# A change to a kernel

A Trainium2 kernel in raw Bass. Each change is traced through the code before it is run; then its result is given, and at the end why.

## The inputs

From the reference program:

~~~python
D_MODEL = 1024
BATCH = 1
SEQ = 256
DEPTH = 2
POOL_GROUPS = 4
POOL_GROUP_DIM = 128
POOL_WIDTH = POOL_GROUPS * POOL_GROUP_DIM
POOL_WINDOWS = (2, 4, 8, 16)
LRU_HEADS = 10
LRU_HEAD_DIM = 128
LRU_WIDTH = LRU_HEADS * LRU_HEAD_DIM
CONV_WIDTH = 4
LRU_C = 8.0
D_FF = 2816
EPS = 1e-6
IN_WIDTH = POOL_WIDTH + 2 * LRU_WIDTH + 2 * D_MODEL
GRID_W = 64
CTX_LEN = 256
N_MIXERS = 2
RMS_EPS = 1e-6
RW_HEAD = 64
RW_WIDTH = D_MODEL
RW_HEADS = RW_WIDTH // RW_HEAD
W_LORA = 64
A_LORA = 64
RW_IN_COLS = 4 * RW_WIDTH + 2 * (W_LORA + A_LORA)
RW_MIX_COLS = 3 * RW_WIDTH + 2 * (W_LORA + A_LORA)
GN_EPS = 64e-5
DA_HEADS = 8
DA_HEAD = 64
DA_VHEAD = 2 * DA_HEAD
DA_QW = DA_HEADS * 2 * DA_HEAD
DA_VW = DA_HEADS * DA_VHEAD
DA_GW = DA_VW
DA_IN_COLS = 2 * DA_QW + DA_VW + DA_GW
SUBLN_EPS = 1e-5
ROPE_THETA = 10000.0
ROPE_FREQS = DA_HEAD // 4
Q_BLOCK = 128
N_A = (DEPTH + 1) // 2
N_B = DEPTH // 2
_drawn_inputs = setup_inputs
def setup_inputs(seed=0):
    out = dict(first_inputs(seed))
    for name, value in second_inputs(seed + 1).items():
        if name != "x":
            out[name + "_2"] = value
    return out
def setup_inputs(seed=0):
    import zlib
    import numpy as np
    out = dict(_drawn_inputs(seed))
    spreads = {}
    factors = {'norm_ffn1': 4.375,
     'norm_mix': 3.768,
     'pool_b': 6.376,
     'conv_b': 3.109,
     'lru_b_a': 8.0,
     'lru_b_x': 8.0,
     'norm_ffn2': 5.512,
     'final_norm': 2.673,
     'norm_g_2': 6.323,
     'rw_w2_2': 64.0,
     'rw_a0_2': 6.805,
     'rw_a2_2': 7.511,
     'rw_ka_2': 2.861,
     'rw_gn_g_2': 64.0,
     'rw_gn_b_2': 64.0,
     'da_qn_2': 64.0,
     'da_kn_2': 64.0,
     'da_lam_2': 5.321,
     'da_subln_2': 64.0,
     'rw_kk_2': 8.0}
    for name, (base, spread) in spreads.items():
        noise = np.random.default_rng([zlib.crc32(name.encode()), seed]).standard_normal(out[name].shape)
        drawn = base * np.exp(spread * noise) if base else spread * noise
        out[name] = jnp.asarray(drawn.astype(out[name].dtype))
    for name, factor in factors.items():
        out[name] = (out[name] * factor).astype(out[name].dtype)
    return out
~~~

## The kernel

This version passes the check below. Parts that the changes do not touch are left out, as marked.

~~~python
import math
import numpy as np
import concourse.bass as bass
from concourse import mybir
F32 = mybir.dt.float32
ALU = mybir.AluOpType
ACT = mybir.ActivationFunctionType
AX_X = mybir.AxisListType.X
P = 128
D = 1024
DC = D // P
T = 256
EPS = 1e-6
LAYERS = 2
# ... lines 15 to 22 left out
SLOT_TILES = 16
RING = 5
BANKS = 8
def slots_of(tiles):
    return -(-tiles // (SLOT_TILES * RING)) * RING
MIXER_TILES = (PG + 2 * LH + 2 * DC) * DC + 2 * LH + PG + PG * DC + LH * DC + DC * DC
MIXER_PAD = -MIXER_TILES % SLOT_TILES
FIRST_TILES = 2 * 3 * FC * DC + MIXER_TILES + MIXER_PAD
FIRST_SLOTS = -(-LAYERS * FIRST_TILES // SLOT_TILES)
# ... lines 32 to 39 left out
HEAD = 64
PAIRS = D // (2 * HEAD)
# ... lines 42 to 44 left out
DECAY = math.exp(-0.5)
CHUNK = 64
STEPS = T2 // CHUNK
LEVELS = 6
GROUPS = STEPS // 2
TURNS = PAIRS * GROUPS
# ... lines 51 to 54 left out
ROPE_FREQS = HEAD // 4
# ... lines 56 to 58 left out
SCALE = HEAD ** -0.5
P2, NP2 = columns(("norm_g", 2 * DC), ("ada_b", 2 * 3 * DC), ("mu", 3 * DC + 2), ("w0", 2 * DC), ("a0", 2 * DC),
                  ("kk", DC), ("ka", DC), ("rk", DC), ("gn_g", DC), ("gn_b", DC), ("qn", 1), ("kn", 1), ("subln", 1))
MOD_CHUNKS = 4
# ... lines 63 to 65 left out
SECOND_A_SLOTS, SECOND_B_SLOTS = SECOND_A_TILES // SLOT_TILES, SECOND_B_TILES // SLOT_TILES
LOADS_BEFORE_A = FIRST_SLOTS
SECOND_A_FROM = FIRST_SLOTS % RING
# ... lines 69 to 71 left out
RING_AT_REST = RING + LOADS_BEFORE_B
def part_left(ring_slot):
    return RING + LOADS_BEFORE_A + ring_slot - SECOND_A_FROM + 1
FIRST_PAIR_PARTS_LEFT = part_left(SECOND_A_FROM + SECOND_A_SLOTS - 3)
LAST_PART_LEFT = part_left(SECOND_A_FROM + SECOND_A_SLOTS - 5)
def landed_before(ring_part):
    return len(range(ring_part, LOADS_BEFORE_B, RING)) - (ring_part < RING_SHIFT)
def constants():
    t = np.arange(T)
    inv = np.stack([1.0 / np.minimum(t + 1, w) for w in WINDOWS])
    i = np.arange(CHUNK)
    table = {
        "inv_count": np.broadcast_to(inv.reshape(1, -1), (P, PG * T)),
        "identity": np.eye(P),
        "same_head": np.kron(np.eye(2), np.ones((HEAD, HEAD))),
        "minus_earlier": np.tile(-1.0 * (i[:, None] < i[None, :]), (2, 1)),
        "one": np.tile(np.eye(CHUNK), (2, 1)),
# ... lines 89 to 98 left out
    f = np.arange(HEAD)
# ... lines 100 to 102 left out
    turn = np.zeros((HEAD, HEAD))
    for m in range(HEAD):
# ... lines 105 to 133 left out
class Order:
    def __init__(self, after=None, follow=None, **lanes):
# ... lines 136 to 144 left out
    def add(self, name, by, lane="main"):
        self.lane_place[name] = lane, len(self.in_lane[lane])
        self.in_lane[lane].append(name)
        self.count[by] += 1
        self.taken_by[name] = by, self.count[by]
        self.place[name] = len(self.names)
        self.names.append(name)
    def take_earlier(self, name, passed):
        by, n = self.taken_by[name]
        self.taken_by[name] = by, n - len(passed)
        for one in passed:
            by, n = self.taken_by[one]
            self.taken_by[one] = by, n + 1
# ... lines 158 to 162 left out
    def taken(self, name):
        by, n = self.taken_by[name]
        return self.taken0[by] + n
# ... lines 166 to 190 left out
def first_order():
    o = Order()
    def feed_forward(lay, ffn, f):
# ... lines 194 to 202 left out
        for i, units in enumerate(DOWN_PLAN):
# ... lines 204 to 236 left out
    for i, bank in enumerate((3, 4, 1, 2, 0, 6, 7, 5)):
# ... lines 238 to 240 left out
RKV_UNITS = 3 * DC // 2
KK_AFTER = {DC // 2 + 1 + i: (2 * i, 2 * i + 1) for i in range(PAIRS // 2)}
FINAL_AFTER = 1
UNIT_BANKS = ("p16", "p7", "p23", "p45")
def second_a_order():
    o = Order(FIRST, follow={"late": "main", "side": "main"}, main=(0, 1, 2, 5, 6, 7), late=(), side=())
    o.add(("x", "mean_square"), "act")
    for m in (4 * DC, 4 * DC + 1):
        o.add(("rw_in", m), "act")
    for u in range(RKV_UNITS):
        for bank in UNIT_BANKS:
            o.add(("rkv", u, bank), "dve")
        if u == FINAL_AFTER:
            o.add(("final", "mean_square"), "act")
        for n in KK_AFTER.get(u, ()):
            o.add(("kk_sums", n), "act")
    left = [o.bank(name) for name in o.in_lane["main"]]
# ... lines 258 to 268 stand in the diff
SECOND_A = second_a_order()
PLACES = ("bk_turned", "middle", "v_turned", "kv", "end")
def scan_tiles(q, place):
    pair, g = divmod(q, GROUPS)
    inside, ahead, behind = 0 <= pair < PAIRS, pair + 1 < PAIRS, pair >= 1
    if place in ("bk_turned", "v_turned", "kv"):
        return [(place, q, "act")] if inside else []
    names = []
    if place == "middle":
        if q == 0:
            names += [("w", 1, 0, "act"), ("w", 1, 1, "act")]
        if g == 0 and ahead:
            names += [("kk_norm", pair + 1, "dve")]
        if g == 1 and inside:
# ... lines 283 to 285 left out
    if place == "end":
# ... lines 287 to 292 left out
        if g == 3 and pair + 2 < PAIRS:
            names += [("w", pair + 2, 0, "act"), ("w", pair + 2, 1, "act")]
    return names
def scan_order():
    o = Order(SECOND_A, main=(6, 7))
    for q in range((PAIRS + 1) * GROUPS):
# ... lines 299 to 305 left out
def second_b_order():
# ... lines 307 to 311 left out
    for i, item in enumerate(ITEMS):
# ... lines 313 to 344 left out
    for i in range(1, HALVES):
        behind = [("probs_turned", i - 1)] + ([("v_turned", i // 2)] if i % 2 == 0 else [])
        for name in behind:
            o.take_earlier(name, [("scores", i, 0), ("scores", i, 1)])
    return o
SECOND_B = second_b_order()
class Semaphores:
    def __init__(self, nc):
        new = nc.alloc_semaphore
        self.first_half_landed = new("first_half_landed")
        self.slot_landed = [new(f"slot_landed_{r}") for r in range(RING)]
        self.bank_full = new("bank_full")
        self.slot_used = new("slot_used")
# ... lines 358 to 362 left out
        self.act_taken = new("act_taken")
# ... lines 364 to 406 left out
        self.mixed = new("mixed")
        self.lora_zeroed = new("lora_zeroed")
        self.lora_in = new("lora_in")
        self.kk_squared = new("kk_squared")
        self.kk_rooted = new("kk_rooted")
# ... lines 412 to 414 left out
        self.kk_inverse = new("kk_inverse")
# ... lines 416 to 479 left out
class PeStream:
# ... lines 481 to 488 left out
    def wait_for_slot(self, slot):
        self.pe.wait_ge(self.s.slot_landed[slot % RING], (self.landed(slot % RING) + slot // RING + 1) * 16)
# ... lines 491 to 498 left out
    def product(self, name, moving, n=T, ready=None, out=None, last=True, amid=None):
        out = self.bank(name, n) if out is None else out
        for kc, rhs in enumerate(moving):
# ... lines 502 to 512 left out
            elif self.to_release:
                mm.then_inc(self.s.slot_used, self.to_release)
# ... lines 515 to 531 left out
    def finish(self, slots):
# ... lines 533 to 536 left out
        if left:
            self.pe.drain().then_inc(self.s.slot_used, left)
        self.to_release = 0
def build(nc, weights, ada_in, x_in, p1_in, lam_in, const_in, ctx_in, p2_in, c_in, lora_in, lam_vec_in, out):
# ... lines 541 to 560 left out
    eps = keep.take(6)
# ... lines 562 to 598 left out
    lora_of = second.take(2, 2, T2)
# ... lines 600 to 639 left out
    lora_lo = second.take(2, T2)
    restart = second.take(T2)
    scratch = second.take(T2)
    tmp = second.take(T2)
    kk_root = second.take(PAIRS, 4, 2)
# ... lines 645 to 692 left out
    def direction(n, d, eng, tt, ts, link, t_):
# ... lines 694 to 696 left out
        eng.wait_ge(s.slot_used, RING_AT_REST if n else FIRST_PAIR_PARTS_LEFT)
# ... lines 698 to 710 left out
        tt(blocks(bk_[:, :, CHUNK:]), t4, w4, ALU.mult).then_inc(done, 1)
# ... lines 712 to 718 left out
    with nc.Block() as block:
        @block.sync
        def _(sp):
            for dst, src in ((x, x_in), (p1, p1_in)):
                sp.dma_start(dst, src).then_inc(s.loaded, 16)
            for i in range(LOADS_BEFORE_B):
                r = i % RING
                sp.wait_ge(s.slot_used, i + 1)
# ... lines 727 to 732 left out
            sp.wait_ge(s.slot_used, RING_AT_REST)
            for i in range(SECOND_B_SLOTS):
# ... lines 735 to 737 left out
                elif i == 1:
                    sp.wait_ge(s.os_full, STEPS * (PAIRS - 1))
                elif i == 2:
                    sp.wait_ge(s.act_taken, SCAN.taken(("bk_turned", TURNS - 1)))
                elif i == 3:
                    sp.wait_ge(s.os_full, STEPS * PAIRS)
                elif i == 4:
                    sp.wait_ge(s.act_taken, SCAN.taken(("v_turned", TURNS - 1)))
                else:
                    sp.wait_ge(s.slot_used, RING + LOADS_BEFORE_B + i - RING + 1)
# ... lines 748 to 753 left out
        def _(pe):
            st = PeStream(nc, pe, ring, psum, s)
            pe.sem_inc(s.slot_used, RING)
# ... lines 757 to 770 left out
            for lay in range(LAYERS):
                xgs = [xg[:, kc, :] for kc in range(DC)]
                def up(ffn, f, i):
# ... lines 774 to 780 left out
                    def block(bank, n, left, kind, right):
                        last = bank.shape[1] // P - 1
                        for pair in range(DC // 2):
                            mm = nc.tensor.matmul(bank[:, n * P:(n + 1) * P], left[:, kind, pair, :], right[:, pair, :],
                                                  start=(n == 0 and pair == 0), stop=(n == last and pair == DC // 2 - 1))
                            if st.to_release:
                                mm.then_inc(s.slot_used, st.to_release)
# ... lines 788 to 816 left out
                def down(ffn, f):
                    out_ = {}
                    for i, units in enumerate(DOWN_PLAN):
# ... lines 820 to 830 left out
                        for unit, pairs in units:
                            for bank, products in (("first", first), ("second", second)):
# ... lines 833 to 835 left out
                                for n, (left, kind, right) in enumerate(products):
                                    for place, pair in pairs:
# ... lines 838 to 842 left out
                                        if st.to_release:
                                            mm.then_inc(s.slot_used, st.to_release)
# ... lines 845 to 903 left out
            lora_banks = [st.bank(("rw_in", m), T2) for m in loras]
            for c in range(2):
                st.k = at
                for i in range(2):
                    for kc in range(DC):
# ... lines 909 to 913 left out
                        mm = nc.tensor.matmul(lora_banks[i][:, c * T:(c + 1) * T], ring[:, slot % RING, tile_ * P:(tile_ + 1) * P],
# ... lines 915 to 924 left out
            def rw_in(m):
                st.product(("rw_in", m), [h2[:, kc, :] for kc in range(DC)], n=T2)
            def rkv_unit(u):
# ... lines 928 to 930 left out
                w = ring[:, slot % RING, :].rearrange("p (w q c) -> p w q c", w=4, q=QUADS)
                sum_ = sums_a[u % 2]
                t1, t2, t4, t3 = h_forms
                def block(out_, n, left, kind, right, closes):
                    for pair in range(DC // 2):
                        mm = nc.tensor.matmul(out_[:, n * T:(n + 1) * T], left[:, kind, pair, :], right[:, pair, :],
                                              start=(n == 0 and pair == 0), stop=(closes and pair == DC // 2 - 1))
                        if st.to_release:
                            mm.then_inc(s.slot_used, st.to_release)
# ... lines 940 to 959 left out
            st.all_banks_empty(SECOND_A)
            for u in range(RKV_UNITS):
# ... lines 962 to 966 left out
                for n in KK_AFTER.get(u, ()):
                    pe.wait_ge(s.kk_squared, n + 1)
                    token_sums(st.bank(("kk_sums", n), 8), kk_scratch[n % 2])
            same_head, identity = c_view("same_head"), c_view("identity")
            halves = (slice(0, HEAD), slice(HEAD, P))
            mm_ = nc.tensor.matmul
            stack_at = [psum[:, bank, :].rearrange("p (u t) -> p u t", u=4) for bank in STACK_BANKS]
            ps_u = [psum[0:CHUNK, bank, at:at + P].rearrange("p (u t) -> p u t", u=2) for bank, at in U_BANKS]
# ... lines 975 to 979 left out
            def first_gram(q):
# ... lines 981 to 988 left out
                for u in range(4):
                    jj, d = divmod(u, 2)
                    for h in range(2):
                        alpha = ar[halves[h], b, d, 2 * g + jj, 0:CHUNK]
                        beta = bk[halves[h], b, d, 2 * g + jj, 0:CHUNK]
# ... lines 994 to 1014 left out
            def turned_v(q):
# ... lines 1016 to 1019 left out
                for u in range(4):
                    jj, d = divmod(u, 2)
                    at = (2 * g + jj) * CHUNK
                    if d == 0:
                        at += (2 * DC + pair) * T2 - CHUNK
                        src = flat_v[:, at:at + 2 * CHUNK]
                    else:
                        src = v_rev[:, pair % 2, at:at + 2 * CHUNK]
# ... lines 1028 to 1050 left out
            def spread(out_, values):
                for c in range(4):
                    for h in range(2):
                        mm = mm_(out_[halves[h], c * P:(c + 1) * P], values[:, c, h:h + 1].to_broadcast([P, HEAD]), identity,
                                 start=True, stop=True)
                return mm
            def low_rank(out_, kind, n, d):
                i, rows = 0 if kind == "w" else 1, halves[d]
                return mm_(out_, lora_w[rows, i, n, :], lora_of[rows, i, d, :], start=True, stop=True)
            def side(q, place):
                for name in scan_tiles(q, place):
# ... lines 1062 to 1064 left out
                    if kind == "kv":
                        pe.wait_ge(s.gram_taken, q + 1)
                        pe.wait_ge(s.act_taken, SCAN.taken(("v_turned", q)))
                        for u in range(4):
                            jj, d = divmod(u, 2)
                            for h in range(2):
                                mm = mm_(out_[halves[h], u * HEAD:(u + 1) * HEAD], gram_at(q % 2, jj, d, h)[HEAD:P, 0:CHUNK],
                                         uv[HEAD:P, q % 2, u, h * HEAD:(h + 1) * HEAD], start=True, stop=True)
                    elif kind == "kk_norm":
                        mm = spread(out_, kk_root[:, n, :, :])
# ... lines 1075 to 1090 left out
            def state_product(k):
# ... lines 1092 to 1096 left out
                for d in range(2):
                    for h in range(2):
                        mm = mm_(ps_z[halves[h], d, :], ar[halves[h], pair % 2, d, 2 * g + jj, 0:CHUNK],
                                 s_state[halves[h], d, :], start=True, stop=True)
                mm.then_inc(s.z_full, 1)
            def solve(k):
# ... lines 1103 to 1106 left out
                for d in range(2):
                    for h in range(2):
                        mm = mm_(ps_u[h][:, d, :], y_done[halves[h], q % 2, 2 * jj + d, :],
                                 z_buf[halves[h], 0, d * HEAD:(d + 1) * HEAD], start=True, stop=True)
                mm.then_inc(s.u_full, 1)
            def out_and_state(k):
# ... lines 1113 to 1116 left out
                for d in range(2):
                    for h in range(2):
                        mm_(ps_o[halves[h], d, :], s_state[halves[h], d, :], ar[halves[h], pair % 2, d, 2 * g + jj, CHUNK:],
                            start=True, stop=False)
                for d in range(2):
                    for h in range(2):
                        mm_(ps_o[halves[h], d, :], uv[:, par, 2 * jj + d, h * HEAD:(h + 1) * HEAD],
                            gram_at(par, jj, d, h)[:, CHUNK:], start=False, stop=True)
                for d in range(2):
                    for h in range(2):
                        cols = slice(h * HEAD, (h + 1) * HEAD)
# ... lines 1128 to 1140 stand in the diff
                rw_in(m)
            first_gram(0)
            rw_in(4 * DC - 2)
            lower_product(0, 1)
            last_gate = st.bank(("rw_in", 4 * DC - 1), T2)
            for kc in range(DC):
                if kc == DC // 2:
                    next_inverse(0, 1)
                mm = st.piece(last_gate, h2[:, kc, :], kc == 0, kc == DC - 1)
            mm.then_inc(s.bank_full, 1)
            lower_product(0, 2)
# ... lines 1152 to 1157 left out
            for q in range(TURNS):
# ... lines 1159 to 1172 left out
                side(q, "middle")
# ... lines 1174 to 1185 left out
                side(q, "kv")
# ... lines 1187 to 1192 left out
                side(q, "end")
# ... lines 1194 to 1196 left out
            def rw_out(pieces):
                for kc, m in pieces:
                    pe.wait_ge(s.y_ready, kc + 1)
                    mm = sb.piece(psum[:, SECOND_B.bank(("rw_out", m)), :], gate[:, kc, :], kc == 0, False)
                    if sb.to_release:
                        mm.then_inc(s.slot_used, sb.to_release)
# ... lines 1203 to 1219 left out
            side(TURNS + 1, "end")
            some(4, pieces)
            side(TURNS + 2, "end")
            some(4, pieces)
            side(TURNS + 3, "middle")
            some(6, pieces)
            pe.wait_ge(s.dve_taken, SCAN.taken(("o_norm", PAIRS - 1)))
            pe.wait_ge(s.act_taken, SCAN.taken(("o_var", PAIRS - 1)))
# ... lines 1228 to 1258 left out
            for c in range(2):
                sb.k = at
                for h in range(2):
                    for kc in range(DC):
# ... lines 1263 to 1267 left out
                        mm = mm_(first_banks[h][:, c * T:(c + 1) * T], ring[:, slot % RING, i * P:(i + 1) * P],
# ... lines 1269 to 1274 left out
            for i, (kind, h) in enumerate(ITEMS):
# ... lines 1276 to 1281 left out
            def half_of_v(h, half):
                out_ = v_bank[h % 2] if half else sb.bank(("v", h), T2)
                v_bank[h % 2] = out_
                for kc in range(half * 4, half * 4 + 4):
# ... lines 1286 to 1288 left out
                    elif sb.to_release:
                        mm.then_inc(s.slot_used, sb.to_release)
# ... lines 1291 to 1336 left out
            mm_(sb.bank(("lam",), 2), mean_of_d[0:HEAD, :], lam_cols[0:HEAD, 0:2], start=True, stop=True)\
# ... lines 1338 to 1384 left out
        def _(act):
            act.wait_ge(s.loaded, 2 * 16)
            act.wait_ge(s.tables_ready, 1)
            for lay in range(LAYERS):
                def scale_and_square(name, feed_forwards):
                    for m in range(DC):
# ... lines 1391 to 1394 left out
                        nc.scalar.activation(xg[:, m, :], x[:, m, :], ACT.Copy,
# ... lines 1396 to 1398 left out
                def root_mean_square(name):
                    act.wait_ge(s.bank_full, FIRST.full(name))
                    nc.scalar.activation(rms, psum[:, FIRST.bank(name), 0:T], ACT.Sqrt,
                                         bias=eps[:, 0:1]).then_inc(s.act_taken, 1)
                def feed_forward(ffn, no):
# ... lines 1404 to 1422 left out
                    for i in range(UP_UNITS):
# ... lines 1424 to 1428 left out
                        nc.scalar.activation(u_pad[:, i % 2, PAD:PAD + P], psum[:, FIRST.bank(first), 0:P],
                                             ACT.Copy).then_inc(s.p1_copied, 1)
# ... lines 1431 to 1440 left out
                for h in range(LH):
                    for name, dst, b in (("gate_a", t_half, "b_a"), ("gate_x", i_gate, "b_x")):
                        act.wait_ge(s.bank_full, FIRST.full((lay, name, h)))
                        nc.scalar.activation(dst[:, h, :], psum[:, FIRST.bank((lay, name, h)), 0:T], ACT.Sigmoid,
                                             bias=p1_col(lay, b, h)).then_inc(s.act_taken, 1)
                for h in range(LH):
                    act.wait_ge(s.act_taken, FIRST.taken((lay, "gate_x", h)))
                    nc.scalar.activation(t_half[:, h, :], t_half[:, h, :], ACT.Tanh,
                                         scale=lam[:, lay * LH + h:lay * LH + h + 1]).then_inc(s.lru_tanh_done, 1)
                for h in range(LH):
                    act.wait_ge(s.lru_tanh_done, lay * LH + h + 1)
                    nc.scalar.activation(root[:, h, :], t_half[:, h, :], ACT.Sqrt).then_inc(s.lru_root_done, 1)
# ... lines 1453 to 1460 left out
            nc.scalar.activation(root_gain, root_gain, ACT.Sqrt, bias=eps[:, 0:1]).then_inc(s.root_gain_done, 1)
# ... lines 1462 to 1466 left out
            def shift_h(m, c):
                part = h2[:, m, c * T:(c + 1) * T]
                nc.scalar.activation(part, part, ACT.Identity, bias=mod[:, 0, m, c:c + 1]).then_inc(s.h_ready, 1)
# ... lines 1470 to 1477 left out
            act.wait_ge(s.bank_full, SECOND_A.full(name))
            nc.scalar.activation(rstd, psum[:, SECOND_A.bank(name), 0:T], ACT.Sqrt, bias=eps[:, 1:2]).then_inc(s.act_taken, 1)
# ... lines 1480 to 1483 left out
            for i, m in enumerate((4 * DC, 4 * DC + 1)):
                act.wait_ge(s.bank_full, SECOND_A.full(("rw_in", m)))
                nc.scalar.activation(shift_pad[:, i, :, 1:T + 1],
                                     psum[:, SECOND_A.bank(("rw_in", m)), :].rearrange("p (s t) -> p s t", s=2),
                                     ACT.Copy).then_inc(s.act_taken, 1)
            def take_kk_sums(n):
                name = ("kk_sums", n)
                act.wait_ge(s.bank_full, SECOND_A.full(name))
                nc.scalar.activation(kk_root[:, n, :, :], psum[:, SECOND_A.bank(name), 0:8].rearrange("p (c h) -> p c h", h=2),
                                     ACT.Copy).then_inc(s.act_taken, 1)
            for u in range(RKV_UNITS):
                if u == FINAL_AFTER + 1:
                    name = ("final", "mean_square")
                    act.wait_ge(s.bank_full, SECOND_A.full(name))
                    nc.scalar.activation(rms, psum[:, SECOND_A.bank(name), 0:T], ACT.Sqrt,
                                         bias=eps[:, 0:1]).then_inc(s.act_taken, 1)
                for n in KK_AFTER.get(u - 1, ()):
                    take_kk_sums(n)
                if u >= 1:
                    act.wait_ge(s.dve_taken, SECOND_A.taken(("rkv", u - 1, "p23")))
                act.wait_ge(s.bank_full, SECOND_A.full(("rkv", u, "p16")))
                nc.scalar.activation(p1_and_v[:, 0:T], psum[:, SECOND_A.bank(("rkv", u, "p16")), 0:T],
                                     ACT.Copy).then_inc(s.rkv_p1, 1)
                for n in KK_AFTER.get(u, ()):
# ... lines 1508 to 1521 stand in the diff
                                     ACT.Silu).then_inc(s.act_taken, 1)
            def scan_tile(*name):
                order = SECOND_A if name in SECOND_A.place else SCAN
                act.wait_ge(s.bank_full, order.full(name))
                return psum[:, order.bank(name), :]
            def exponentials(n, d):
                act.wait_ge(s.decays_summed, 2 * n + d + 1)
                w_ = w_of(n)[:, d, :]
                nc.scalar.activation(prod[d][:, :, 1:], w_.rearrange("p (j t) -> p j t", t=CHUNK), ACT.Exp, scale=-1.0)
                nc.scalar.activation(p_end[:, n % 2, d, :], w_[:, CHUNK - 1::CHUNK], ACT.Exp,
                                     scale=-1.0).then_inc(s.ends_taken, 1)
                act.wait_ge(s.ends_taken, 2 * n + d + 1)
                nc.scalar.activation(w_, w_, ACT.Exp).then_inc(s.products_ready, 1)
            def take_gates(kind, n):
                if kind == "w" and n >= 1:
                    act.wait_ge(s.bonus_in, n)
                i, dst, scale, bias = (0, w_of(n), DECAY / 2, eps[:, 4:5]) if kind == "w" else (1, a_of(n), 0.5, eps[:, 5:6])
                order = SCAN if n else SECOND_A
                for d in range(2):
# ... lines 1541 to 1544 left out
                    nc.scalar.activation(dst[:, d, :].rearrange("p (s t) -> p s t", s=2), src, ACT.Tanh,
                                         scale=0.5, bias=half_b[:, at:at + 1]).then_inc(s.act_taken, 1)
                act.wait_ge(s.act_taken, order.taken((kind, n, 1)))
                nc.scalar.activation(dst, dst, ACT.Identity, scale=scale, bias=bias).then_inc(s.wa_ready, 1)
            def reverse_values(n):
                nc.scalar.activation(v_rev[:, n % 2, CHUNK:].rearrange("p (s t) -> p s t", s=2),
                                     rkv[:, 2 * DC + n, :].rearrange("p (s t) -> p s t", s=2)[:, :, ::-1],
                                     ACT.Copy).then_inc(s.reversed_ready, 1)
            def side_head(q):
                pair, g = divmod(q, GROUPS)
                n = pair + 1
                if g == 0 and n < PAIRS:
                    reverse_values(n)
                if g == 1 and n < PAIRS:
# ... lines 1559 to 1562 left out
                if g == 3 and pair >= 1:
# ... lines 1564 to 1566 left out
                    nc.scalar.activation(o_root, src, ACT.Sqrt, bias=eps[:, 2:3],
                                         scale=1.0 / HEAD).then_inc(s.act_taken, 1)
            def side_middle(q):
# ... lines 1570 to 1572 left out
                if g == 1 and pair + 1 < PAIRS:
# ... lines 1574 to 1579 left out
            def take_inverse(q, level):
                b = q % 2
                act.wait_ge(s.xy_full[b], level_count(q, level))
                if level < LEVELS - 1:
                    ins = nc.scalar.activation(xy[:, b, :, :, :], ps_xy[b], ACT.Copy)
                else:
                    ins = nc.scalar.activation(y_done[:, b, :, :], ps_xy[b][:, 1, :, :], ACT.Copy)
                ins.then_inc(s.xy_taken[b], 1)
            def take_turned_bk(q):
                src = scan_tile("bk_turned", q)
                nc.scalar.activation(bk_t[:, q % 2, :, :], src.rearrange("p (u t) -> p u t", u=4),
                                     ACT.Copy).then_inc(s.act_taken, 1)
            def take_turned_v(q):
                src = scan_tile("v_turned", q)
                nc.scalar.activation(uv[CHUNK:P, q % 2, :, :], src[CHUNK:P, :].rearrange("p (u t) -> p u t", u=4),
                                     ACT.Copy).then_inc(s.act_taken, 1)
            def take_kv(q):
                src = scan_tile("kv", q)
                nc.scalar.activation(kv_buf[q % 2], src[:, 0:4 * HEAD], ACT.Copy).then_inc(s.act_taken, 1)
            def take_u(k):
                q, jj = divmod(k, 2)
                act.wait_ge(s.u_full, k + 1)
                for h, (bank, at) in enumerate(U_BANKS):
                    ins = nc.scalar.activation(
                        uv[0:CHUNK, q % 2, 2 * jj:2 * jj + 2, h * HEAD:(h + 1) * HEAD],
                        psum[0:CHUNK, bank, at:at + P].rearrange("p (u t) -> p u t", u=2), ACT.Copy, scale=-1.0)
                ins.then_inc(s.u_taken, 1)
            def take_o(k):
                q, jj = divmod(k, 2)
                pair, g = divmod(q, GROUPS)
                act.wait_ge(s.os_full, k + 1)
                if g == 0 and jj == 0 and pair >= 1:
                    act.wait_ge(s.o_summed, pair)
# ... lines 1613 to 1628 stand in the diff
            take_gate(4 * DC - 1)
            take_inverse(0, 2)
            for q in range(TURNS):
                ahead, k = q + 1 < TURNS, 2 * (q - 1)
                side_head(q)
                if k >= 0:
                    take_u(k)
                take_inverse(q, 3)
                take_turned_bk(q)
                if k >= 0:
                    take_o(k)
# ... lines 1640 to 1668 left out
            def root_of(c):
                nc.scalar.activation(norm_buf[:, c * T:(c + 1) * T], tile_b("da_mean_square", c, n=T), ACT.Sqrt,
                                     bias=eps[:, 0:1]).then_inc(s.act_taken, 1)
            root_of(0)
            root_of(1)
            for c in range(2):
                for m in range(DC):
                    act.wait_ge(s.h_scaled, (1 + c) * DC + m + 1)
                    part = h2[:, m, c * T:(c + 1) * T]
                    nc.scalar.activation(part, part, ACT.Identity, bias=mod[:, 1, m, c:c + 1]).then_inc(s.h_ready, 1)
            def root_of_item(i):
# ... lines 1680 to 1683 left out
                nc.scalar.activation(norms[:, i % 2, 0:n], src, ACT.Sqrt, bias=eps[:, 0:1]).then_inc(s.act_taken, 1)
            for i, (kind, h) in enumerate(ITEMS):
# ... lines 1686 to 1688 left out
                nc.scalar.activation(x_all[:, h, :], src, ACT.Copy).then_inc(s.act_taken, 1)
# ... lines 1690 to 1692 left out
            def take_v(h):
                nc.scalar.activation(v_feat[:, h % 2, :], tile_b("v", h), ACT.Copy).then_inc(s.act_taken, 1)
            def take_v_turned(h):
                nc.scalar.activation(v_tok[:, h, :, :], tile_b("v_turned", h).rearrange("p (c e) -> p c e", c=4),
                                     ACT.Copy).then_inc(s.act_taken, 1)
            def take_probs_turned(i):
                h, qb = divmod(i, 2)
                nc.scalar.activation(probs_t[:, h % 2, :, qb * P:(qb + 1) * P],
                                     tile_b("probs_turned", i).rearrange("p (c q) -> p c q", c=4),
                                     ACT.Copy).then_inc(s.act_taken, 1)
            def take_g(h):
                nc.scalar.activation(g_all[:, h, :], tile_b("g", h, n=T), ACT.Copy).then_inc(s.act_taken, 1)
# ... lines 1705 to 1707 left out
            def take_o_sums(h):
                nc.scalar.activation(o_sums[:, h, :], tile_b("o_sums", h, n=2), ACT.Copy).then_inc(s.act_taken, 1)
# ... lines 1710 to 1712 left out
            for i in range(HALVES):
# ... lines 1714 to 1720 left out
                for c in range(2):
                    nc.scalar.activation(probs[:, i % 2, c, :], tile_b("scores", i, c), ACT.Exp,
                                         bias=maxima[:, i % 2, c:c + 1], scale=SCALE,
# ... lines 1724 to 1738 left out
            nc.scalar.activation(o_sums, o_sums, ACT.Sqrt, bias=eps[:, 3:4], scale=float(D // P)).then_inc(s.o_rooted, 1)
# ... lines 1740 to 1746 left out
        def _(pool):
# ... lines 1748 to 1750 left out
            for dst, src in ((lam, lam_in[:, 0:LAYERS * LH]), (c_vecs, c_in), (p2, p2_in), (const, const_in),
                             (final_gain, lam_in[:, LAYERS * LH:]), (lam_vec[0:HEAD, :], lam_vec_in)):
# ... lines 1753 to 1828 left out
            pool.dma_start(lora_w, lora_in).then_inc(s.lora_loaded, 16)
# ... lines 1830 to 1849 left out
            pool.wait_ge(s.mixed, 3 * DC + 2)
            pool.wait_ge(s.dve_taken, SECOND_A.taken(("kk_norm", 0)))
# ... lines 1852 to 1854 left out
            for q in range((PAIRS + 1) * GROUPS):
                pair, g = divmod(q, GROUPS)
                n, was = pair + 1, pair - 1
                ahead, behind = n < PAIRS, was >= 0
# ... lines 1859 to 1876 left out
        def _(dve):
# ... lines 1878 to 1913 left out
            def sum_slot(slot, before, sums_):
                dve.wait_ge(s.slot_landed[slot % RING], (slot // RING + 1) * 16)
                if before is not None:
                    dve.wait_ge(s.slot_used, RING + before + 1)
# ... lines 1918 to 1941 left out
            def modulation(i, order):
# ... lines 1943 to 1947 left out
                bias = p2[:, at:at + MOD_CHUNKS]
                stt(dst, src, float(D), bias.unsqueeze(2).to_broadcast([P, MOD_CHUNKS, 2]), ALU.mult,
                    ALU.add).then_inc(s.dve_taken, 1)
            for lay in range(LAYERS):
# ... lines 1952 to 1958 left out
                def inverse_rms(name):
                    dve.wait_ge(s.act_taken, FIRST.taken(name))
                    link(nc.vector.reciprocal(rstd, rms))
                def feed_forward(ffn, no):
# ... lines 1963 to 1978 left out
                    for half in range(2):
                        part = slice(half * DC // 2, (half + 1) * DC // 2)
# ... lines 1981 to 2008 left out
                    for i, units in enumerate(DOWN_PLAN):
# ... lines 2010 to 2018 left out
                        if f == FFNS - 1 and i == CONTEXT_AFTER:
                            dve.wait_ge(s.act_taken, FIRST.taken(("context", "mean_square")))
                            nc.vector.reciprocal(rms, rms).then_inc(s.ctx_inverse, 1)
# ... lines 2022 to 2095 left out
                for h in range(LH):
# ... lines 2097 to 2099 left out
                    for n, tiles_ in enumerate(MOD_BEHIND_GELU):
# ... lines 2101 to 2110 left out
                def recurrence(h):
# ... lines 2112 to 2114 left out
                    link(nc.vector.reciprocal(scr[:, 1, :], scr[:, 0, :]))
# ... lines 2116 to 2144 left out
            def sum_rkv(u):
                slot = FIRST_SLOTS + 1 + u
# ... lines 2147 to 2149 left out
            dve.wait_ge(s.act_taken, SECOND_A.taken(("x", "mean_square")))
            link(nc.vector.reciprocal(rstd, rstd))
# ... lines 2152 to 2156 left out
            link(ts(mean_of_head, c_view("same_head"), 1.0 / HEAD, None, ALU.mult))
# ... lines 2158 to 2166 left out
            def mix(i, pad, dst, mu):
# ... lines 2168 to 2173 left out
                stt(dst, t_, p2_col("mu", mu), here, ALU.mult, ALU.add).then_inc(s.mixed, 1)
                dve.wait_ge(s.mixed, i + 1)
            for i in range(2):
                dve.wait_ge(s.act_taken, SECOND_A.taken(("rw_in", 4 * DC + i)))
                mix(i, i, lora_lo[:, i, :], 3 * DC + i)
            for u in range(RKV_UNITS):
                p16, p7, p23, p45 = (psum[:, SECOND_A.bank(("rkv", u, bank)), :] for bank in UNIT_BANKS)
                p1_, v_ = p1_and_v[:, 0:T], p1_and_v[:, T:]
                first_, second_ = shift_pad[:, 0, :, 1:T + 1], shift_pad[:, 1, :, 1:T + 1]
                dve.wait_ge(s.rkv_p1, u + 1)
                tt(v_, p1_, p16[:, T:], ALU.add).then_inc(s.dve_taken, 1)
                dve.wait_ge(s.dve_taken, SECOND_A.taken(("rkv", u, "p16")))
                dve.wait_ge(s.bank_full, SECOND_A.full(("rkv", u, "p7")))
# ... lines 2187 to 2192 stand in the diff
                dve.wait_ge(s.bank_full, SECOND_A.full(("rkv", u, "p45")))
                tt(second_, streams(p45), y_of_rkv.unsqueeze(1).to_broadcast([P, 2, T]), ALU.subtract).then_inc(s.rkv_in, 1)
                dve.wait_ge(s.dve_taken, SECOND_A.taken(("rkv", u, "p23")))
                tt(first_[:, 1, :], first_[:, 1, :], p45[:, T:], ALU.subtract).then_inc(s.dve_taken, 1)
                dve.wait_ge(s.rkv_in, u + 1)
                dve.wait_ge(s.dve_taken, SECOND_A.taken(("rkv", u, "p45")))
                for i in range(2):
                    m = 2 * u + i
                    mix(2 + m, i, rkv[:, m, :], m)
# ... lines 2202 to 2212 stand in the diff
            link(nc.vector.memset(v_rev[:, :, 0:CHUNK], 0.0))
            nc.vector.memset(s_state, 0.0).then_inc(s.s_updated, 1)
            def sum_decays(n):
                dve.wait_ge(s.wa_ready, 2 * n + 1)
                for d in range(2):
                    w_ = w_of(n)[:, d, :]
                    nc.vector.tensor_tensor_scan(w_, restart, w_, 0.0, ALU.mult, ALU.add).then_inc(s.decays_summed, 1)
            def side_head(q):
                pair, g = divmod(q, GROUPS)
                if g == 2 and pair >= 1:
                    name = ("o_mean", pair - 1)
# ... lines 2224 to 2229 left out
            def side_middle(q):
                pair, g = divmod(q, GROUPS)
                if g == 0 and pair < PAIRS - 1:
                    dve.wait_ge(s.pair_ready, pairs_ready(pair, 1))
                    scale_keys(pair + 1, SCAN)
                if g == 1 and 0 <= pair < PAIRS:
# ... lines 2236 to 2242 left out
            def invert_deviation(q):
                pair, g = divmod(q, GROUPS)
                if g == 3 and pair >= 1:
                    dve.wait_ge(s.act_taken, SCAN.taken(("o_var", pair - 1)))
                    nc.vector.reciprocal(o_root, o_root).then_inc(s.o_inverse, 1)
            sum_decays(0)
            dve.wait_ge(s.x_moved, DC)
            scale_keys(0, SECOND_A)
# ... lines 2251 to 2254 left out
            assert C_AT["minus_above0"] == at + CHUNK
            minus_pairs = const[:, at:at + 2 * CHUNK].rearrange("p (i t) -> p i t", i=2).unsqueeze(2)\
                .to_broadcast([P, 2, 4, CHUNK])
# ... lines 2258 to 2284 left out
            def update_state(k):
# ... lines 2286 to 2293 left out
                tt(s_state, s_state, p_end[:, pair % 2, :, step:step + 1].to_broadcast([P, 2, HEAD]),
# ... lines 2295 to 2299 left out
            for q in range(TURNS):
# ... lines 2301 to 2319 left out
                if q % GROUPS == 0 and q // GROUPS + 1 < PAIRS:
# ... lines 2321 to 2337 left out
            tt(lam_cols[0:HEAD, 0:2], lam_vec[0:HEAD, 0::2], lam_vec[0:HEAD, 1::2], ALU.mult).then_inc(s.lam_in, 1)
            def add_gated(m, c):
                part = slice(c * T, (c + 1) * T)
# ... lines 2341 to 2347 left out
            for c in range(2):
                part = slice(c * T, (c + 1) * T)
                dve.wait_ge(s.act_taken, SECOND_B.taken(("da_mean_square", c)))
                link(nc.vector.reciprocal(norm_buf[:, part], norm_buf[:, part]))
# ... lines 2352 to 2356 left out
            for i in range(len(ITEMS) + 1):
                if i < len(ITEMS):
# ... lines 2359 to 2362 left out
                    link(nc.vector.reciprocal(norm, norm))
# ... lines 2364 to 2378 left out
            for i in range(HALVES):
# ... lines 2380 to 2386 left out
                link(nc.vector.reciprocal(sums[:, b, :], sums[:, b, :]))
# ... lines 2388 to 2393 left out
            nc.vector.reciprocal(o_sums, o_sums).then_inc(s.o_scales, 1)
# ... lines 2395 to 2411 left out
def kernel(**inputs):
# ... lines 2413 to 2446 left out
    rw_in = tiles(a["rw_in_2"][0])
# ... lines 2448 to 2488 left out
~~~

## The check

Each version is built for the chip and then run in the instruction-level simulator with its race detector on. The run must end, and the outputs must be finite and agree with the reference within bounds. A version can fail by a data race, a semaphore race, a deadlock, NaN or inf, wrong values, a read of memory that it has not written, or a refusal by the build. The simulator fills memory that was never written with NaN and refuses most reads of bytes that still belong to an earlier tile.

## Change 1, to the kernel above

~~~diff
--- before.py
+++ after.py
@@ -258,11 +258,11 @@
     for lane, banks in (("late", (0, 1, 2, 5)), ("side", (6, 7))):
         o.banks[lane] = sorted(banks, key=lambda bank: len(left) - 1 - left[::-1].index(bank))
     for m in range(3 * DC, 4 * DC):
+        if m < 3 * DC + 2:
+            kind = "wa"[m - 3 * DC]
+            o.add((kind, 0, 0), "act", "side")
+            o.add((kind, 0, 1), "act", "side")
         o.add(("rw_in", m), "act", "late")
-        if m == 3 * DC:
-            for kind in ("w", "a"):
-                o.add((kind, 0, 0), "act", "side")
-                o.add((kind, 0, 1), "act", "side")
         if m == 3 * DC + 1:
             o.add(("kk_norm", 0), "dve", "side")
     return o
@@ -1128,13 +1128,12 @@
                         mm = mm_(ps_s[halves[h], d, :], bk_t[:, par, 2 * jj + d, cols], uv[:, par, 2 * jj + d, cols],
                                  start=True, stop=True)
                 mm.then_inc(s.os_full, 1)
-            rw_in(3 * DC)
             pe.wait_ge(s.lora_in, 4)
             pe.wait_ge(s.lora_loaded, 16)
-            for kind in ("w", "a"):
+            for i, kind in enumerate("wa"):
                 for d in range(2):
                     low_rank(st.bank((kind, 0, d), T2), kind, 0, d).then_inc(s.bank_full, 1)
-            rw_in(3 * DC + 1)
+                rw_in(3 * DC + i)
             pe.wait_ge(s.kk_inverse, 1)
             spread(st.bank(("kk_norm", 0), T2), kk_root[:, 0, :, :]).then_inc(s.bank_full, 1)
             for m in range(3 * DC + 2, 3 * DC + 6):
@@ -1508,14 +1507,16 @@
                     act.wait_ge(s.mixed, 2 + DC + n + 1)
                     nc.scalar.activation(kk_scratch[n % 2], rkv[:, DC + n, :], ACT.Square,
                                          scale=p2_col("kk", n)).then_inc(s.kk_squared, 1)
-            act.wait_ge(s.act_taken, SECOND_A.taken(("kk_sums", PAIRS - 1)))
-            nc.scalar.activation(kk_root, kk_root, ACT.Sqrt, bias=eps[:, 1:2]).then_inc(s.kk_rooted, 1)
-            act.wait_ge(s.lora_zeroed, 1)
-            for i in range(2):
-                act.wait_ge(s.mixed, i + 1)
-                for d, rows in enumerate((slice(0, HEAD), slice(HEAD, P))):
-                    nc.scalar.activation(lora_of[rows, i, d, :], lora_lo[rows, i, :],
-                                         ACT.Copy if i else ACT.Tanh).then_inc(s.lora_in, 1)
+                if u == RKV_UNITS - 2:
+                    act.wait_ge(s.act_taken, SECOND_A.taken(("kk_sums", PAIRS - 1)))
+                    nc.scalar.activation(kk_root, kk_root, ACT.Sqrt, bias=eps[:, 1:2]).then_inc(s.kk_rooted, 1)
+                if u == RKV_UNITS - 1:
+                    act.wait_ge(s.mixed, 2)
+                    act.wait_ge(s.lora_zeroed, 1)
+                    for i in range(2):
+                        for d, rows in enumerate((slice(0, HEAD), slice(HEAD, P))):
+                            nc.scalar.activation(lora_of[rows, i, d, :], lora_lo[rows, i, :],
+                                                 ACT.Copy if i else ACT.Tanh).then_inc(s.lora_in, 1)
             def take_gate(m):
                 act.wait_ge(s.bank_full, SECOND_A.full(("rw_in", m)))
                 nc.scalar.activation(gate[:, m - 3 * DC, :], psum[:, SECOND_A.bank(("rw_in", m)), :],
@@ -1613,16 +1614,16 @@
                 at = (2 * g + jj) * CHUNK
                 nc.scalar.activation(o_dir[:, :, at:at + CHUNK], psum[:, 0:2, 128:192],
                                      ACT.Copy).then_inc(s.o_taken, 1)
-            take_gate(3 * DC)
-            act.wait_ge(s.mixed, 3 * DC + 2)
-            act.wait_ge(s.slot_used, LAST_PART_LEFT)
-            reverse_values(0)
             act.wait_ge(s.x_moved, DC)
             take_gates("w", 0)
             take_gates("a", 0)
-            take_gate(3 * DC + 1)
+            act.wait_ge(s.slot_used, LAST_PART_LEFT)
             for d in range(2):
                 exponentials(0, d)
+            act.wait_ge(s.mixed, 3 * DC + 2)
+            reverse_values(0)
+            take_gate(3 * DC)
+            take_gate(3 * DC + 1)
             for m in range(3 * DC + 2, 4 * DC - 1):
                 take_gate(m)
             take_inverse(0, 1)
@@ -2187,6 +2188,13 @@
                 tt(y_of_rkv, v_, p7[:, 0:T], ALU.add).then_inc(s.dve_taken, 1)
                 if u + 1 < RKV_UNITS:
                     sum_rkv(u + 1)
+                else:
+                    dve.wait_ge(s.slot_used, RING + FIRST_SLOTS + u + 1)
+                    nc.vector.memset(lora_of, 0.0).then_inc(s.lora_zeroed, 1)
+                    link(nc.vector.memset(restart, 1.0))
+                    link(nc.vector.memset(restart[:, ::CHUNK], 0.0))
+                    dve.wait_ge(s.kk_rooted, 1)
+                    nc.vector.reciprocal(kk_root, kk_root).then_inc(s.kk_inverse, 1)
                 dve.wait_ge(s.bank_full, SECOND_A.full(("rkv", u, "p23")))
                 tt(first_, streams(p1_and_v), streams(p23), ALU.add).then_inc(s.dve_taken, 1)
                 dve.wait_ge(s.dve_taken, SECOND_A.taken(("rkv", u, "p7")))
@@ -2202,11 +2210,6 @@
                 if u == FINAL_AFTER + 1:
                     dve.wait_ge(s.act_taken, SECOND_A.taken(("final", "mean_square")))
                     nc.vector.reciprocal(rms, rms).then_inc(s.x_inverse, 1)
-            nc.vector.memset(lora_of, 0.0).then_inc(s.lora_zeroed, 1)
-            link(nc.vector.memset(restart, 1.0))
-            link(nc.vector.memset(restart[:, ::CHUNK], 0.0))
-            dve.wait_ge(s.kk_rooted, 1)
-            nc.vector.reciprocal(kk_root, kk_root).then_inc(s.kk_inverse, 1)
             dve.wait_ge(s.slot_used, LAST_PART_LEFT)
             for one in prod:
                 link(nc.vector.memset(one[:, :, 0:1], 1.0))
~~~

### Trace

1. Hunks, in diff order.
- `second_a_order`: the side-lane names (w,0,0), (w,0,1) now precede ("rw_in", 24) and (a,0,0), (a,0,1) precede ("rw_in", 25). DC = 8, so 3*DC = 24. This touches `taken` and `full` of the names in lanes late (banks 0,1,2,5) and side (banks 6,7).
- PE: w low-rank pair, `rw_in(24)`, a low-rank pair, `rw_in(25)`.
- ACT, rkv loop: the root of `kk_root` moves to u = RKV_UNITS - 2, and the `lora_of` copies move to u = RKV_UNITS - 1. Semaphores kk_rooted, lora_in, mixed, lora_zeroed.
- ACT after the loop: `take_gates("w", 0)`, `take_gates("a", 0)`, the LAST_PART_LEFT wait, `exponentials`, `reverse_values(0)`, then `take_gate(24)` and `take_gate(25)`.
- DVE: memsets of `lora_of` and `restart` and the reciprocal of `kk_root` go into the else branch of u = 11, behind a new slot_used wait.
- DVE: the old copies of those lines go away.

2. Order against PE. `add` appends to `in_lane` and `names`. Within lane late the names remain 24, 25, 26, ...; within side they remain w0, w1, a0, a1, kk_norm. The order within each lane is unchanged. In the whole list the sequence is w0, w1, rw24, a0, a1, rw25, kk_norm, rw26. PE issues `low_rank` w0, w1, `rw_in(24)`, a0, a1, `rw_in(25)`, kk_norm: the same sequence. The bank_full order therefore agrees with the names.

3. Order against ACT. `add` does `self.count[by] += 1` and stores that count in `taken_by`. Let N be the `taken` value of the last "act" name before this stretch. The new list gives w0 = N+1, w1 = N+2, rw24 = N+3, a0 = N+4, a1 = N+5, rw25 = N+6. kk_norm is counted under "dve". No `take_earlier` stands in this function's tail, which the diff shows down to `return o`.

4. Before the change, the list was rw24 = N+1, w0 = N+2, w1 = N+3, a0 = N+4, a1 = N+5, rw25 = N+6. ACT ran `take_gate(24)`, then the w pair, the a pair, and `take_gate(25)`: exact agreement. Does the new ACT program agree with the new list?

5. New ACT program: `take_gates("w", 0)` makes two Tanh activations, each with `.then_inc(s.act_taken, 1)`: N+1, N+2. Its wait `act.wait_ge(s.act_taken, order.taken((kind, n, 1)))`, with order SECOND_A since n = 0, asks N+2 and passes. `take_gates("a", 0)` makes two more: N+3, N+4. Its wait asks `SECOND_A.taken(("a", 0, 1))` = N+5.

6. Can anything else raise act_taken to N+5? The next printed increment is in `take_gate(3 * DC)`, whose activation ends with `.then_inc(s.act_taken, 1)`. It stands on the same ACT queue after this wait, past `exponentials` and `reverse_values`. Between the pairs, the Identity activation raises wa_ready, not act_taken. `take_kk_sums`, the roots and the earlier copies belong to names before N. ACT cannot pass a wait to run a later instruction: the Trainium skill's tensor engine page states that the ACT queue is strict FIFO. So ACT waits for ever with act_taken at N+4.

7. Was N really reached, and not exceeded? The moved ACT pieces raise kk_rooted and lora_in only, so the act_taken total ahead of the gates is as before the change, and at that total the old program's wait for (a,0,1) was met exactly by its fifth increment. The finding is an off-by-one of the list against ACT's own sequence. Lines 1541 to 1544 are left out, but they are unchanged and lie in the per-d loop; in the old program, with the same lines, the count of act_taken agreed with the list.

8. Can something fail before that? The kk root at u = 10: KK_AFTER is {5: (0,1), 6: (2,3), 7: (4,5), 8: (6,7)}. `take_kk_sums` for pairs 6 and 7 runs at u = 9, so the wait for `taken(("kk_sums", 7))` is met at u = 10. That wait also stands between those writes and the Sqrt. Closed.

9. Does the u = 11 exchange make a cycle? ACT waits for dve_taken of p23 at u = 10, copies p16 and raises rkv_p1 before it waits for lora_zeroed. DVE at u = 11 needs rkv_p1 = 12, bank_full of p7, and slot_used RING+FIRST_SLOTS+12, that is unit 10's slot released (slots count from FIRST_SLOTS + 1 + u). It then zeroes `lora_of` and waits for kk_rooted, which ACT raised at u = 10. There is no cycle here. The `lora_of` copies wait for mixed 2 and lora_zeroed. Reciprocal after Sqrt is ordered by kk_rooted. The aliasing of `lora_of` and `restart` with `sums_a` or the ring lies in left-out allocation lines; no verdict on it.

10. Does PE reach the w and a tiles? It waits for lora_in 4, raised by the four copies at u = 11, and lora_loaded 16. Tiles a0, a1 reuse banks 6 and 7 after w0, w1, whose `taken` values N+1, N+2 ACT has reached. So ACT does obtain bank_full for a0 and a1, and goes on into the failing wait rather than halting earlier.

11. A second consequence of the same mismatch: `rw_in(28)` is the fifth tile of the four-bank lane late, so it reuses the bank of rw24 and would ask rw24's `taken`, N+3. The a0 Tanh supplies that value while rw24 is still unread, so PE may overwrite rw24. The read that would conflict is in `take_gate(24)`, which ACT never reaches, so the overwrite meets no such read. `rw_in(29)` would want N+6 for rw25's bank and stops.

12. LAST_PART_LEFT on ACT, moved after the gates, is not reached. DVE's `sum_decays(0)` may run for wa_ready 1, but the a gates' wa_ready never comes from the stalled Identity.

13. Ranking. The self-wait of ACT for act_taken N+5 at N+4 holds on every schedule. The early permission for rw24's bank is a possible race whose reader is cut off by the stall. The unseen aliasing carries little weight. Forecast: ACT stops in `take_gates("a", 0)`, PE and DVE run dry behind it, and the run ends in a deadlock.

Verdict before the run: it deadlocks (chance of passing: 3 in 100).

### Result

The version deadlocked.

~~~text
DeadlockException: Deadlock detected!
simulate(): machine quiescent with 38 timeline(s) still parked — deadlock:
  Core 0: ACT waits for an instruction of its own.
  Core 0: ACT is stuck at I-16055 (Activation, kernel.py:1549): act_taken (Sem113) is 63 and must be >= 64. ACT I-16070 (Activation, kernel.py:1522) would add 1, but comes 10 instructions after this wait, on the same engine; 254 more instructio
~~~

## Trying a fix

Steps 5 and 6 found it: ACT's stuck wait has 63 = N+4 and needs 64 = N+5; its own later `take_gate` would supply it. `take_earlier` must renumber the two a tiles before gate 24, keeping both engines' new orders; this also cures step 11.

~~~diff
--- before.py
+++ after.py
@@ -266,4 +266,6 @@
         if m == 3 * DC + 1:
             o.add(("kk_norm", 0), "dve", "side")
+            for d in range(2):
+                o.take_earlier(("a", 0, d), [("rw_in", 3 * DC)])
     return o
 SECOND_A = second_a_order()
~~~

The two calls give a0 = N+3, a1 = N+4 and gate 24 = N+5, which is ACT's sequence, while the names keep PE's order. Gate 28 then waits for the real read of gate 24; ACT needs nothing from PE beyond that point to get there. The remaining risk is a race that the deadlock hid: `lora_of`, `restart` or the first pair's gates may share bytes with earlier buffers in left-out allocations. That is the smaller weight. Chance of passing: 83 in 100.

The patched version passed the check.

The pass confirms the renumbering and that no second fault showed behind the stall; the patched version was not run on a chip. The patch cures the fault: every hunk of the change stays, and PE's wait before `rw_in(28)` is only the order that reusing the bank needs; the code that makes `st.bank` wait is in left-out lines. By the code, and not run, `take_gate(3 * DC)` between the two `take_gates` calls would also match the list, but gives up ACT's new order.

## Why change 1 failed

The count that `taken` returns has to follow the sequence in which ACT takes the tiles, while the sequence of the names follows PE. The rule comes from the code: `add` sets both at once, and `take_earlier` changes the count alone. Before the change, both engines ran in the list's sequence.

A chip would hang too (not run): the Trainium skill's debugging page lists unsatisfiable waits as a hang cause.

The trace in hindsight. The forecast was right, and steps 5 and 6 decided it. Step 7 leaned on unprinted lines in the per-d loop, which the result settles: the count stood at exactly N+4. Step 9 left the aliasing of `lora_of` and `restart` open; the pass of the patched version shows no fault there in the simulator. The early reuse of rw24's bank in step 11 is not named by the message; the patched version does not have it, since rw24's count becomes N+5.

To carry over. When a change reorders the list's names, or the takes of an engine that counts them in one semaphore, recount each name's `taken` against that engine's own issue order, separately from the producer's order.
